# A change to a kernel

A Trainium2 kernel in raw Bass. Each change is traced through the code before it is run; then its result is given, and at the end why.

## The inputs

From the reference program:

~~~python
D_MODEL = 1024
BATCH = 1
SEQ = 256
DEPTH = 1
HEAD_DIM = 64
FOX_HEADS = 4
MLA_HEADS = 6
DIL_HEADS = 6
MLA_Q_RANK = 384
MLA_KV_RANK = 256
MLA_NOPE_DIM = 64
MLA_ROPE_DIM = 32
MLA_QK_DIM = MLA_NOPE_DIM + MLA_ROPE_DIM
MLA_V_DIM = 64
ROT_DIM = HEAD_DIM // 4
ROPE_THETA = 500000.0
DILATED_PATTERNS = ((128, 1), (512, 4), (2048, 16))
Q_BLOCK = 128
FOX_WIDTH = FOX_HEADS * HEAD_DIM
MLA_WIDTH = MLA_HEADS * MLA_V_DIM
DIL_WIDTH = DIL_HEADS * HEAD_DIM
MIX_WIDTH = FOX_WIDTH + MLA_WIDTH + DIL_WIDTH
MEM_TOKENS = 256
MEM_HEADS = 4
MEM_WIDTH = MEM_HEADS * HEAD_DIM
N_EXPERTS = 32
TOP_K = 4
D_EXPERT = 1024
SWIGLU_ALPHA = 1.702
SWIGLU_LIMIT = 7.0
MOE_CHUNK = 512
RMS_EPS = 1e-6
IN_SPLIT_SIZES = (FOX_WIDTH, FOX_WIDTH, FOX_WIDTH, FOX_HEADS,
                  MLA_Q_RANK, MLA_KV_RANK, MLA_ROPE_DIM,
                  DIL_WIDTH, DIL_WIDTH, DIL_WIDTH)
IN_SPLIT_POINTS = tuple(int(v) for v in np.cumsum(IN_SPLIT_SIZES)[:-1])
~~~

The reference program's inputs, by name, type and shape:

~~~text
x: float32 [1, 256, 1024]
mem: float32 [1, 256, 1024]
positions: int32 [1, 256]
g_mix: float32 [1, 1024]
w_in: float32 [1, 1024, 2596]
b_forget: float32 [1, 4]
g_qa: float32 [1, 64]
g_ka: float32 [1, 64]
g_cq: float32 [1, 384]
g_ckv: float32 [1, 256]
w_uq: float32 [1, 384, 576]
w_ukv: float32 [1, 256, 768]
g_qb: float32 [1, 96]
g_kb: float32 [1, 96]
g_qc: float32 [1, 64]
g_kc: float32 [1, 64]
g_group: float32 [1, 1024]
w_out: float32 [1, 1024, 1024]
g_xmem: float32 [1, 1024]
g_mem: float32 [1, 1024]
w_mq: float32 [1, 1024, 256]
w_mkv: float32 [1, 1024, 512]
g_qm: float32 [1, 64]
g_km: float32 [1, 64]
w_mo: float32 [1, 256, 1024]
g_ffn: float32 [1, 1024]
w_router: float32 [1, 1024, 32]
b_router: float32 [1, 32]
w_e1: float32 [1, 32, 1024, 2048]
b_e1: float32 [1, 32, 2048]
w_e2: float32 [1, 32, 1024, 1024]
b_e2: float32 [1, 32, 1024]
~~~

## The kernel

This version passes the check below. Parts that the changes do not touch are left out, as marked.

~~~python
import itertools
import math
import numpy as np
import concourse.bass as bass
from concourse import mybir
F32 = mybir.dt.float32
I32 = mybir.dt.int32
ALU = mybir.AluOpType
ACT = mybir.ActivationFunctionType
AX = mybir.AxisListType
P = 128
D = 1024
T = 256
NT = T // P
KC = D // P
# ... lines 16 to 24 left out
E = 32
F = 1024
SLOTS = 64
MAX_ROUNDS = T // SLOTS
# ... lines 29 to 42 left out
U_OF = {n: u for u, n in enumerate(UNIT_NAMES)}
W1_ROWS, W2_ROWS = 4, 8
W1_UNITS, W2_UNITS = KC // W1_ROWS, F // P // W2_ROWS
W1_HALVES, W2_HALVES = 2 * W1_UNITS, 2 * W2_UNITS
UNIT = 2 * F * W1_ROWS
# ... lines 48 to 53 left out
B_W1, B_W2, B_SCAT, B_GATHER, B_HID = 0, 2, 3, 5, 6
def build(nc, x, mem, positions, g_mix, w_in, b_forget, g_qa, g_ka, g_cq, g_ckv, w_uq, w_ukv,
          g_qb, g_kb, g_qc, g_kc, g_group, w_out, g_xmem, g_mem, w_mq, w_mkv, g_qm, g_km,
          w_mo, g_ffn, w_router, b_router, w_e1, b_e1, w_e2, b_e2, out):
    base = 16512
    def at(name, shape, off, dt=F32):
        return nc.alloc_sbuf_tensor_at(name, shape, dt, offset=base + off)
    ring = [at(f"ring{k}", [P, UNIT], 32768 * a) for k, a in enumerate((0, 1, 3, 4, 2))]
    win = {n: at(f"w_in_{n}", [P, KC, b - a], o) for n, (a, b, o) in CHUNKS.items()}
    cqT = at("cq_T", [P, 3, T], 61568)
    ckvT = at("ckv_T", [P, 2, T], 96256)
    wmkv = at("w_mkv_sb", [P, KC, 512], 0)
    wout = at("w_out_sb", [P, KC, D], 16384)
    mlaT = at("mla_T", [P, 2, MLA_H, T], 65536)
    dilT = at("dil_T", [P, 2, 3, T], 77824)
    Vb = at("mla_v", [P, NT, MLA_H, HD], 83968)
    QKb = at("mla_qk", [P, 2, NT, MLA_H, QK], 87040)
    sq = at("squares", [P, 2304], 87040)
    proj = at("proj", [P, NT, IN_W], 98304)
    smalls = at("small_gains", [P, 1096], 119104)
    NBs = at("mask_bias", [P, 2, 384], 123488)
    g_rows = at("gain_rows", [3 * KC, P], 126560)
    gmix_row = at("gain_mix_rows", [KC, P], 127136)
    gmix = at("gain_mix", [P, KC], 127072)
    PT2 = at("probs_T_2", [P, 2, 384], 93184)
    foxT = at("fox_T", [P, 2, 2, T], 126560)
    wukv = at("w_ukv_sb", [P, 2, MLA_H * 128], 131072)
    memx = at("mem_sb", [P, NT, D], 131072)
# ... lines 82 to 88 stand in the diff
    KVm = at("mem_kv", [P, NT, 512], 151552)
    memT = at("mem_kT", [P, 2, T], 155648)
    forget = at("forget_sums", [P, 2, T], 157696)
    SQ = at("head_squares", [P, 2, 3, T], 157696)
    qsq = at("mem_q_squares", [P, 2, T], 157696)
    qmT = at("mem_qT", [P, 2, T], 159744)
    omT = at("mem_oT", [P, 2, T], 161792)
    junk_x2 = at("squares_row", [P, D], 157696)
    Z = 163840
    X = at("x_sb", [P, NT, D], Z)
    H = at("h_sb", [P, NT, D], Z + 8192)
    OT = at("heads_T", [P, KC, T], Z + 8192)
    b1T = at("b1_T", [P, E, 16], Z + 16384)
    hot = at("hot_slot", [P, NT, SLOTS], Z + 18432)
    hotg = at("hot_gate", [P, NT, P], Z + 18944)
    hotT = at("hot_gate_T", [P, T], Z + 19968)
    spread = at("ident_folded", [P, E], Z + 18944)
    spread8 = at("ident_columns", [P, 2], Z + 19072)
    x2_slope = at("root_slope", [P, 1], Z + 19104)
    rank_iota = at("rank_iota", [P, SLOTS], Z + 19200)
# ... lines 109 to 115 left out
    ident = at("ident", [P, P], Z + 23744)
# ... lines 117 to 126 left out
                  ("b_forget", b_forget)]
    small_at = 0
    for n_, a_ in small_list:
        w_ = a_.shape[-1]
        SG[n_] = late_smalls[:, small_at:small_at + w_] if small_at < 160 else smalls[:, small_at - 160:small_at - 160 + w_]
        small_at += w_
    O = Z + 29824
    hT = at("h_T", [P, KC, T], O)
    SCR = at("scratch", [P, 2560], O + 8192)
    Sb, Pb, PTb = (SCR[:, 768 * k:768 * k + 768].rearrange("p (b n) -> p b n", b=2) for k in range(3))
    Pm = at("mem_probs", [P, NT, 4 * T], O + 8192)
    junk_x1 = Pm[:, 1, :]
    rt = at("route", [P, 8, NT, 36], O + 8192)
    gate_twice = at("gate_twice", [P, NT, 3 * E], O + 10496)
    Hs = at("hidden", [P, F], O)
    xgT = at("xg_T", [P, KC // 2, 2, SLOTS], O + 4096)
    xg = at("xg_rows", [P, D // 2], O + 6144)
    glu = at("glu", [P, KC // 2, 2, SLOTS], O + 8192)
# ... lines 145 to 150 stand in the diff
    PS = nc.alloc_psum_tensor("banks", [P, 8, 512], F32)
    sems = {}
    def S(name):
        if name not in sems:
            sems[name] = nc.alloc_semaphore(name)
        return sems[name]
    V, G, A, TE = nc.vector, nc.gpsimd, nc.scalar, nc.tensor
    REQ = {"x": 2, "latents": 4, "fox": 16, "mla": 24, "mem": 2, "dil": 24, "mem_k": 8,
           "x1_0": 1, "x1_1": 1, "x2_0": 1, "x2_1": 1}
    NREQ = sum(REQ.values())
    REQ_AT = dict(zip(REQ, itertools.accumulate(REQ.values(), initial=0)))
    REQ_NO = {n: k for k, n in enumerate(REQ)}
    def cols_of(kind, name):
        a = kind * NREQ + REQ_AT[name]
        return stat[:, a:a + REQ[name]]
    o = 4 * NREQ
    rowmax, rowsum, rowinv = stat[:, o:o + 4], stat[:, o + 4:o + 12], stat[:, o + 12:o + 16]
# ... lines 168 to 208 left out
    def row_cols(q):
        a = P * W1_ROWS * (q // W1_ROWS) + q % W1_ROWS
        return slice(a, a + W1_ROWS * (P - 1) + 1, W1_ROWS)
    def hidden_cols(q, par):
        return slice(2 * q + par, 2 * q + par + W2_ROWS * (P - 1) + 1, W2_ROWS)
    class Banks:
        def __init__(self, first):
            self.first, self.n = first, 0
        def next(self):
            self.n += 1
            return PS[:, self.first + (self.n - 1) % 4, :]
    made, turned_no, left_no = {}, {}, {}
    def bank_of(name):
        return PS[:, 4 + (made[name] - 1) % 4, :]
# ... lines 223 to 227 left out
    def _(pe):
        product, turn = Banks(4), Banks(0)
        held = [None] * 4
        def into(name, release=None):
            bank = product.next()
            made[name] = product.n
# ... lines 234 to 241 left out
        def turn_blocks(name, blocks, rows=P):
            bank = turn.next()
            turned_no[name] = turn.n
            if turn.n > 4:
                pe.wait_ge(S("turned_out"), turn.n - 4)
            for k, src in enumerate(blocks):
                ins = TE.transpose(bank[0:rows, P * k:P * k + P], src, ident[:])
            ins.then_inc(S("turned"), 1)
        def keep_busy(n):
            pe.wait_ge(S("turned_out"), turn.n - 3)
            for _ in range(n):
                TE.matmul(PS[:, turn.n % 4, 0:P], ident[:], ident[:], start=True, stop=True)
# ... lines 254 to 256 left out
        def multiply(name, lhs, rhs, n):
            bank = into(name)
            for c in range(n):
                l, r = lhs(c), rhs(c)
                ins = TE.matmul(bank[:, 0:r.shape[-1]], l, r, start=(c == 0), stop=(c == n - 1))
# ... lines 262 to 268 left out
        def scores(*names):
            banks = [into("score_" + name) for name in names]
            for a, b, q0, n in ((0, 128, 0, P), (128, 384, P, 2 * P)):
                for name, bank in zip(names, banks):
                    q, k = ATT[U_OF[name]][0:2]
                    ins = TE.matmul(bank[:, a:b], q[:, q0:q0 + P], k[:, 0:n],
# ... lines 275 to 277 left out
            if names[0][0] == "f":
                pe.wait_ge(S("mm_out"), left_no["cum"])
                for a, b, q0, n in ((0, 128, 0, P), (128, 384, P, 2 * P)):
                    for name, bank in zip(names, banks):
                        r = slice(E * U_OF[name], E * U_OF[name] + E)
                        ins = TE.matmul(bank[:, a:b], forget[r, 0, q0:q0 + P], forget[r, 1, 0:n], start=False, stop=a > 0)
# ... lines 284 to 289 left out
        def values(p):
            pe.wait_ge(S("turned_out"), turned_no["p_" + PAIRS[p][1]])
            bank = into(f"values{p}", [("v_left", 2 * p + 2)])
            for a, c, at_, (first_, last_) in ((0, 0, 0, (True, True)), (P, 0, P, (True, False)), (2 * P, 1, P, (False, True))):
                for par, name in enumerate(PAIRS[p]):
                    u = U_OF[name]
                    ins = TE.matmul(bank[64 * par:64 * par + 64, at_:at_ + P], ATT[u][2][c], probs_T(u)[:, a:a + P],
                                    start=first_, stop=last_)
            ins.then_inc(S("mm_done"), 1)
        def group_sums(g):
# ... lines 300 to 302 left out
            for t in range(NT):
                ins = TE.matmul(bank[:, t:t + 1], SQ[:, s, 0, t * P:(t + 1) * P], U[:, 2, 0:1], start=True, stop=True)
# ... lines 305 to 313 left out
        for _ in range(4):
            TE.matmul(PS[:, 3, 0:P], ident[:], ident[:], start=True, stop=True)
        pe.wait_ge(S("g_mix_in"), 16)
        bank = turn.next()
        turned_no["gmix"] = turn.n
        TE.transpose(bank[:, 0:KC], gmix_row[:], ident[0:KC, 0:KC]).then_inc(S("turned"), 1)
        pe.wait_ge(S("x0_in"), 16)
        turn_rows("x", X, 0)
        def latent_q(t, part):
            if part == 0:
                into(f"cq{t}")
            for c in range(4 * part, 4 * part + 4):
                ins = TE.matmul(bank_of(f"cq{t}")[:, 0:Q_RANK], rows(t)(c), win["cq"][:, c, :], start=(c == 0),
# ... lines 327 to 329 left out
        pe.wait_ge(S("turned_out"), turned_no["x01"])
# ... lines 331 to 336 left out
        pe.wait_ge(S("turned_out"), turned_no["x11"])
# ... lines 338 to 341 left out
        bank = turn.next()
        turned_no["gains"] = turn.n
        pe.wait_ge(S("turned_out"), turn.n - 4)
        TE.transpose(bank[:, 0:3 * KC], g_rows[:], ident[0:3 * KC, 0:3 * KC]).then_inc(S("turned"), 1)
# ... lines 346 to 355 left out
        pe.wait_ge(S("turned_out"), turned_no["ckv"])
# ... lines 357 to 371 left out
        def forget_sums():
# ... lines 373 to 375 left out
            TE.matmul(bank[:, 0:P], logs[0], U[:, 0, :], start=True, stop=True)
            TE.matmul(bank[:, P:2 * P], logs[0], U[:, 2, :], start=True, stop=False)
            TE.matmul(bank[:, P:2 * P], logs[1], U[:, 0, :], start=False, stop=True).then_inc(S("mm_done"), 1)
        into("cum")
        pe.wait_ge(S("w_in_qc_in"), 16)
        bank = into("qc0")
        for c in range(KC):
            if c == KC - 1:
                forget_sums()
            ins = TE.matmul(bank[:, 0:384], rows(0)(c), win["qc"][:, c, :], start=(c == 0), stop=(c == KC - 1))
        ins.then_inc(S("mm_done"), 1)
        pe.wait_ge(S("turned_out"), turned_no["fox1"])
# ... lines 388 to 403 left out
        pe.wait_ge(S("turned_out"), turned_no["mla12"])
# ... lines 405 to 420 left out
        pe.wait_ge(S("turned_out"), turned_no["mem01"])
# ... lines 422 to 424 left out
        pe.wait_ge(S("turned_out"), turned_no["mem11"])
# ... lines 426 to 435 left out
        pe.wait_ge(S("turned_out"), turned_no["dil1b"])
# ... lines 437 to 467 left out
        def queries(t):
            bank = into(f"q{t}", [("q_left", t + 1)])
            for j in range(2):
                for c in range(KC):
                    if j == 0 and c % 4 == 0:
                        pe.wait_ge(S("turned_out"), turned_no[f"x1_{t}{c // 4}"])
                    ins = TE.matmul(bank[:, P * j:P * j + P], wmq[:, c, P * j:P * j + P], hT[:, c, t * P:(t + 1) * P],
                                    start=(c == 0), stop=(c == KC - 1))
            ins.then_inc(S("mm_done"), 1)
        def query_sums(t):
            pe.wait_ge(S("q_squared"), t + 1)
            bank = into(f"ss{t}")
            for j in range(2):
                ins = TE.matmul(bank[:, j:4:2], qsq[:, j, t * P:(t + 1) * P], halves, start=True, stop=True)
            ins.then_inc(S("mm_done"), 1)
        def mem_scores(t):
            pe.wait_ge(S("q_left"), t + 1)
            banks = [into(f"s{par}{t}", [("mem_exped", 4 * t + 2 * par + 2)]) for par in range(2)]
            for j in range(2):
                for par in range(2):
                    r = 64 * par
                    ins = TE.matmul(banks[par][:, T * j:T * j + T], qmT[r:r + 64, j, t * P:(t + 1) * P],
# ... lines 490 to 496 left out
        def mem_values(t):
            pe.wait_ge(S("turned_out"), turned_no[f"pm{t}1"])
            bank = into(f"o{t}", [("o_left", t + 1)])
            for j in range(2):
                for c in range(2):
                    for par in range(2):
                        a = 256 + 64 * (2 * j + par)
                        b = 512 * par + 256 * j + P * c
                        ins = TE.matmul(bank[64 * par:64 * par + 64, P * j:P * j + P], KVm[:, c, a:a + 64],
                                        H[:, t, b:b + P], start=(c == 0), stop=(c == 1))
# ... lines 507 to 511 left out
        def route(t):
            bank = turn.next()
            turned_no[f"parts{t}"] = turn.n
            pe.wait_ge(S("turned_out"), turn.n - 4)
            for half in range(2):
                pe.wait_ge(S("turned_out"), turned_no[f"x2_{t}{half}"])
                for k in range(4):
                    c = 4 * half + k
                    ins = TE.matmul(bank[E * k:E * k + E, 0:P], router_w[:, c, :], hT[:, c, t * P:(t + 1) * P],
                                    start=(half == 0), stop=(half == 1))
            ins.then_inc(S("turned"), 1)
        def logits(t):
            bank = into(f"router{t}")
            pe.wait_ge(S("turned_out"), turned_no[f"parts{t}"])
            TE.matmul(bank[:, 0:E], parts[:, t, :], spread[:], start=True, stop=True).then_inc(S("mm_done"), 1)
        merge("d", 0, 0)
        merge("d", 0, 1)
        merge("d", 1, 0)
        turn_x("x1_", "wd", 0)
        merge("d", 1, 1)
        pe.wait_ge(S("w_mq_scaled"), 1)
        queries(0)
        turn_x("x1_", "wd", 1)
# ... lines 535 to 547 stand in the diff
        pe.wait_ge(S("w_mo_in"), 16)
        mem_values(0)
        mem_out(0, 0)
        mem_out(0, 1)
        turn_probs(1)
        turn_x_half("x2_", "mo", 0, 0)
        mem_values(1)
        turn_x_half("x2_", "mo", 0, 1)
        mem_out(1, 0)
        pe.wait_ge(S("router_scaled"), 1)
        route(0)
        mem_out(1, 1)
        turn_x_half("x2_", "mo", 1, 0)
        logits(0)
        turn_x_half("x2_", "mo", 1, 1)
        route(1)
        logits(1)
        mask = rt[:, 5]
        keep_busy(5)
        bank = into("ranks")
        pe.wait_ge(S("mask_ready"), 1)
        TE.matmul(bank[:, 0:E], U[:, 1, :], mask[:, 0, 0:E], start=True, stop=True)
        TE.matmul(bank[:, E:2 * E], U[:, 2, :], mask[:, 0, 0:E], start=True, stop=False)
        pe.wait_ge(S("mask_ready"), 2)
        TE.matmul(bank[:, E:2 * E], U[:, 1, :], mask[:, 1, 0:E], start=False, stop=True).then_inc(S("mm_done"), 1)
        bank = into("count", [("counted", 1)])
# ... lines 574 to 589 stand in the diff
                                    H[:, t, 512 * h:512 * h + 512], start=(t == 0), stop=(t == NT - 1))
            ins.then_inc(S("gathered"), 1)
        def turn_gathered(i):
            pe.wait_ge(S("xg_out"), i + 1)
            for q in range(KC // 2):
                ins = TE.transpose(PS[:, B_GATHER, P * q:P * q + P], xg[:, row_cols(q)], ident[:])
            ins.then_inc(S("xg_turned"), 1)
        def turn_hot(i):
            pe.wait_ge(S("added"), NT * (i + 1))
            pe.wait_ge(S("hotg_made"), i + 1)
            for t in range(NT):
                ins = TE.transpose(PS[:, B_SCAT, t * P:(t + 1) * P], hotg[:, t, :], ident[:])
            ins.then_inc(S("hot_turned"), 1)
        def scatter(i, t, first=B_SCAT):
            pe.wait_ge(S("hotT_out"), i + 1)
            pe.wait_ge(S("y_out"), i + 1)
            if t and first == B_SCAT:
                pe.wait_ge(S("added"), NT * (i + 1) + t)
            for h in range(2):
                a = SLOTS * h
                ins = TE.matmul(PS[:, first + h, :], hotT[a:a + SLOTS, t * P:(t + 1) * P], Ys[a:a + SLOTS, :],
                                start=True, stop=True)
            ins.then_inc(S("scattered"), 1)
        def give_biases(t):
            if t:
                pe.wait_ge(S("added"), t)
            else:
                pe.wait_ge(S("gateT_out"), 1)
                pe.wait_ge(S("b2_in"), 32)
                pe.wait_ge(S("counted"), 1)
            for b in range(2):
                r = slice(64 * b, 64 * b + E)
                ins = TE.matmul(PS[:, B_SCAT + b, :], rt_gateT[r, t * P:(t + 1) * P], b2s[r, :], start=True, stop=True)
            ins.then_inc(S("scattered"), 1)
        def multiply_w1(i, units, c):
            u, j = c // W1_ROWS, c % W1_ROWS
            slot, loads, halved = units(u)
            if j == 0:
# ... lines 628 to 634 stand in the diff
            left = xgT[:, c % 4, c // 4, :]
            for b in range(2):
                for h in range(2):
                    ins = TE.matmul(PS[SLOTS * h:SLOTS * h + SLOTS, B_W1 + b, :], left,
                                    ring[slot][:, 2 * F * j:2 * F * j + 2 * F]
                                    .rearrange("p (m r) -> p m r", r=16)[:, 64 * b:64 * b + 64, 8 * h:8 * h + 8],
                                    start=(c == 0), stop=(c == KC - 1))
            if j % 2:
                ins.then_inc(S("w1_used"), 1)
        def multiply_w2(i, units, pair, last=False):
            for c in (2 * pair, 2 * pair + 1):
                slot, loads, halved = units(0)
                if c == 0:
                    pe.wait_ge(S(f"landed{slot}"), 16 * loads)
                elif last and (c % 2 == 0 or c == KC - 1):
                    pe.wait_ge(S(f"last_landed{c}"), 16)
                elif c == KC // 2:
                    pe.wait_ge(S(f"rest_landed{slot}"), 16 * halved)
                if c == 0:
                    pe.wait_ge(S("act_ready"), i + 1)
                    if not (isinstance(i, int) and i == 0):
                        pe.wait_ge(S("y_out"), i)
                for h in range(2):
                    ins = TE.matmul(PS[SLOTS * h:SLOTS * h + SLOTS, B_W2, :], actT[:, c % 4, c // 4, :],
# ... lines 659 to 662 left out
        def turn_hidden(i):
            pe.wait_ge(S("hidden_out"), i + 1)
            if not (isinstance(i, int) and i == 0):
                pe.wait_ge(S("lin_summed"), i)
            for par in range(2):
                for q in range(KC // 2):
                    ins = TE.transpose(PS[:, B_HID + par, P * q:P * q + P],
                                       Hs[:, hidden_cols(q, par)], ident[:])
# ... lines 671 to 675 left out
        def step(g, q, end=False):
            i = GROUP * g + (2 + q)
            w1, w2 = (of_group(g, n, 3 if end else 2) for n in (PER_STEP * q, PER_STEP * q + W1_UNITS))
            for c in range(KC):
                multiply_w1(i, w1, c)
                if c == AT_TURN:
                    turn_hot(i - 2)
                if c in AT_SCATTER:
                    scatter(i - 2, AT_SCATTER.index(c))
                if c == AT_GATHER and not end:
                    gather(i + 1)
                if c == AT_GATHER_TURN and not end:
                    turn_gathered(i + 1)
            if end:
                turn_hidden(i)
            for k in range(KC // 2):
                multiply_w2(i - 1, w2, k)
                if end and k == 1:
                    turn_hot(i - 1)
                elif k == AT_HIDDEN:
                    turn_hidden(i)
# ... lines 697 to 705 stand in the diff
            if c == AT_GATHER:
                gather(1)
            if c == AT_GATHER_TURN:
                turn_gathered(1)
        give_biases(0)
        for c in range(KC):
            multiply_w1(1, first(2), c)
            if c == 1:
                pe.wait_ge(S("more_known"), 1)
                turn_hidden(0)
            if c == AT_GATHER:
                gather(2)
            if c == AT_GATHER_TURN:
                turn_gathered(2)
        for k in range(KC // 2):
            multiply_w2(0, first(4), k)
            if k == 0:
# ... lines 723 to 743 left out
    def _(sp):
# ... lines 745 to 758 left out
        sp.wait_ge(S("mm_done"), made["qk1"])
        sp.dma_start(wmkv[:], w_mkv[0].rearrange("(c p) n -> p c n", p=P)).then_inc(S("w_mkv_in"), 16)
        sp.wait_ge(S("mm_done"), made["ukv11"])
        sp.dma_start(memx[:], mem[0].rearrange("(t p) d -> p t d", p=P)).then_inc(S("mem_in"), 16)
        sp.wait_ge(S("mm_done"), made["kc1"])
        sp.dma_start(wout[:], w_out[0].rearrange("(c p) n -> p c n", p=P)).then_inc(S("w_out_in"), 16)
        def load_w1(e, u, slot):
            sp.dma_start(ring[slot][:], w1_v[e, u]).then_inc(S(f"landed{slot}"), 16)
        def load_w1_half(e, u, half, slot):
            a = slice(HALF * half, HALF * half + HALF)
            sp.dma_start(ring[slot][:, a], w1_v[e, u, :, a]).then_inc(S(f"{('', 'rest_')[half]}landed{slot}"), 16)
        def load_w2(e, slot):
            sp.dma_start(ring[slot][:], w2_v[e]).then_inc(S(f"landed{slot}"), 16)
        def load_w2_half(e, half, slot):
            a = slice(HALF * half, HALF * half + HALF)
            sp.dma_start(ring[slot][:, a], w2_v[e, :, a]).then_inc(S(f"{('', 'rest_')[half]}landed{slot}"), 16)
        w1_v = w_e1[0].rearrange("e (c p j) n -> e c p (j n)", p=P, j=W1_ROWS)
        w2_v = w_e2[0].rearrange("e (p j) n -> e p (j n)", j=W2_ROWS)
        sp.wait_ge(S("mm_done"), made["vc1"])
        load_w1_half(0, 1, 1, 1)
        sp.wait_ge(S("turned"), turned_no["mem11"])
        sp.dma_start(wmq[:], w_mq[0].rearrange("(c p) n -> p c n", p=P)).then_inc(S("w_mq_in"), 16)
        sp.wait_ge(S("turned"), turned_no["dil1b"])
        sp.dma_start(wmo[:], w_mo[0].rearrange("(c p) n -> p c n", p=P)).then_inc(S("w_mo_in"), 16)
        sp.dma_start(router_w[:], w_router[0].rearrange("(c p) n -> p c n", p=P)).then_inc(S("router_in"), 16)
# ... lines 784 to 801 stand in the diff
        sp.wait_ge(S("rows_gained"), 2 * NT)
        load_w1_half(1, 1, 1, 3)
        def wait_used(g, n):
            i = GROUP * g + (2 + n // PER_STEP)
            r = n % PER_STEP
            if r < W1_UNITS:
                sp.wait_ge(S("w1_used"), W1_HALVES * i + 2 * (r + 1))
            else:
                sp.wait_ge(S("w2_used"), W2_HALVES * i)
        def load_group(g, first=False, end=False):
            for n in range(PER_STEP * GROUP):
                i = GROUP * g + (2 + n // PER_STEP)
                r, slot = n % PER_STEP, n % RING
                if first and n < RING:
                    for half in range(2):
                        if n < 2 * W1_UNITS:
                            sp.wait_ge(S("w1_used"), 2 * n + half + 1)
                        else:
# ... lines 820 to 822 left out
                        else:
                            load_w2_half(i - 1, half, slot)
# ... lines 825 to 830 left out
                if end and n // PER_STEP == GROUP - 1:
                    for half in range(2):
                        if r < W1_UNITS:
                            load_w1_half(w1_e, r, half, slot)
                        else:
                            load_w2_half(w2_e, half, slot)
                elif r < W1_UNITS:
# ... lines 838 to 856 left out
    def _(pool):
# ... lines 858 to 862 left out
        link(G.memset(ident[:], 0.0))
        G.affine_select(out=ident[:], in_=ident[:], pattern=[[-1, P]], compare_op=ALU.not_equal, fill=1.0,
# ... lines 865 to 947 left out
        pool.wait_ge(S("turned_out"), turned_no["gains"])
# ... lines 949 to 955 left out
        G.iota(iota[:], pattern=[[0, 2], [1, SLOTS]], base=0, channel_multiplier=0,
               allow_small_or_imprecise_dtypes=True)
        G.iota(rank_iota[:], pattern=[[1, SLOTS]], base=1, channel_multiplier=0, allow_small_or_imprecise_dtypes=True)
# ... lines 959 to 962 left out
        for t in range(NT):
            for half in range(2):
                a = slice(512 * half, 512 * half + 512)
                pool.wait_ge(S("mm_out"), left_no[f"mo{t}{half}"])
                G.tensor_tensor(H[:, t, a], X[:, t, a], gain0[:, a], ALU.mult).then_inc(S("rows_gained"), 1)
        pool.wait_ge(S("tables_clear"), 1)
        pool.wait_ge(S("tables_made"), 1)
        def hot_for_gather(i):
            pool.wait_ge(S("gathered"), i)
            G.tensor_copy(pick[:, 0, :], slot_of[:, :, bass.ds(i, 1)].rearrange("p t a -> p (t a)"))
            pool.drain()
            for t in range(NT):
                ins = G.tensor_scalar(hot[:, t, :], iota[:, 0:SLOTS], pick[:, 0, t:t + 1], y2[t],
                                      ALU.is_equal, ALU.mult)
            ins.then_inc(S("hot_made"), 1)
# ... lines 978 to 998 left out
    def _(act):
        turned = Banks(0)
        squares_n = [0]
        act.dma_start(gmix_row[:], g_mix[0].rearrange("(c p) -> c p", p=P)).then_inc(S("g_mix_in"), 16)
        for k, g in enumerate((g_group, g_xmem, g_ffn)):
# ... lines 1004 to 1006 left out
        def leave(name, out_ap, k, cols, rows=P):
            src = turned.next()
            assert turned.n == turned_no[name]
            act.wait_ge(S("turned"), turned.n)
            A.copy(out_ap, src[0:rows, 0:cols] if k is None else
                   src[0:rows, 0:cols].rearrange("p (a b) -> p a b", a=k)).then_inc(S("turned_out"), 1)
        def square(name, pieces):
# ... lines 1014 to 1017 left out
            for out_ap, in_ap, col in pieces:
                ins = A.activation(out_ap, in_ap, ACT.Square, accum_out=col) if col is not None else \
                    A.activation(out_ap, in_ap, ACT.Square)
            ins.then_inc(S("squared"), 1)
        def turned_rows(name, t):
            for half in range(2):
                leave(f"{name}{t}{half}", hT[:, 4 * half:4 * half + 4, t * P:(t + 1) * P], 4, 512)
        scored = [0]
        def p_leaves(name):
            u = U_OF[name]
            freed = probs_T_freed(u)
            if freed is not None:
                act.wait_ge(S("mm_done"), made[f"values{freed}"])
            leave("p_" + name, probs_T(u), None, 384)
        def values_leave(p):
# ... lines 1033 to 1035 left out
            act.wait_ge(S("mm_done"), made[f"values{p}"])
            A.activation(OT[:, p, :], src_, ACT.Copy, scale=ggroup[:, p:p + 1]).then_inc(S("v_left"), 1)
            if g == "d" and p == first_:
                act.wait_ge(S("mm_done"), made["sums_f"])
            A.activation(SQ[:, "fmd".index(g) % 2, p - first_, :], src_, ACT.Square).then_inc(S("v_left"), 1)
        def exps(name):
# ... lines 1042 to 1044 left out
            for t, (a, b) in enumerate([(0, cols - 256), (cols - 256, cols)]):
                c = 2 * (u % 2) + t
                ins = A.activation(Pb[:, u % 2, a:b], Sb[:, u % 2, a:b], ACT.Exp, bias=rowmax[:, c:c + 1],
                                   accum_out=rowsum[:, 2 * (u % 4) + t:2 * (u % 4) + t + 1])
            ins.then_inc(S("exped"), 1)
        leave("gmix", gmix[:], None, KC)
# ... lines 1051 to 1053 left out
        for _ in range(2 * NT):
            turned.next()
# ... lines 1056 to 1059 left out
        A.activation(rope[:, 5], rope[:, 3], ACT.Sin, scale=0.5)
        A.activation(rope[:, 4], rope[:, 3], ACT.Sin).then_inc(S("sines"), 1)
        src = turned.next()
        act.wait_ge(S("turned"), turned_no["gains"])
        act.wait_ge(S("turned_out"), turned_no["x11"])
        A.copy(ggroup, src[:, 0:KC])
        A.copy(gcol[:].rearrange("p k c -> p (k c)"), src[:, KC:3 * KC]).then_inc(S("turned_out"), 1)
# ... lines 1067 to 1074 left out
        for t in range(NT):
            leave(f"cq{t}", cqT[:, :, t * P:(t + 1) * P], 3, Q_RANK)
        leave("ckv", ckvT[:], 2, 512)
# ... lines 1078 to 1082 left out
        leave("fox0", foxT[:, 0], 2, 512)
        leave("fox1", foxT[:, 1], 2, 512)
        act.wait_ge(S("forget_abs"), 1)
        A.activation(fe, fe, ACT.Exp, scale=-1.0).then_inc(S("forget_exped"), 1)
        act.wait_ge(S("forget_exped"), 1)
        A.activation(fe, fe, ACT.Ln, bias=1.0).then_inc(S("forget_log"), 1)
        act.wait_ge(S("mem_in"), 16)
        square("mem", [(H[:, t, :], memx[:, t, :], cols_of(0, "mem")[:, t:t + 1]) for t in range(NT)])
# ... lines 1091 to 1099 left out
        for w in range(2):
            for pair in range(3):
                leave(f"mla{w}{pair}", mlaT[0:QK, w, 2 * pair:2 * pair + 2, :], 2, 512, QK)
# ... lines 1103 to 1115 left out
        act.wait_ge(S("mm_done"), made["vc1"])
# ... lines 1117 to 1126 left out
        for w in range(2):
            leave(f"dil{w}a", dilT[:, w, 0:2, :], 2, 512)
            leave(f"dil{w}b", dilT[:, w, 2, :], None, 256)
# ... lines 1130 to 1144 left out
        leave("mem_kT", memT[:], 2, 512)
# ... lines 1146 to 1148 left out
        def query_squares(t):
            act.wait_ge(S("q_left"), t + 1)
            A.activation(qsq[:, :, t * P:(t + 1) * P], qmT[:, :, t * P:(t + 1) * P],
                         ACT.Square).then_inc(S("q_squared"), 1)
        def mem_exps(t):
            act.wait_ge(S("probs_scaled"), t + 1)
            for par in range(2):
                for j in range(2):
                    k = 4 * t + 2 * par + j
                    A.activation(Pm[:, t, 512 * par + T * j:512 * par + T * j + T],
                                 bank_of(f"s{par}{t}")[:, T * j:T * j + T], ACT.Exp, bias=q_bias[:, k:k + 1],
                                 scale=q_y[:, k:k + 1], accum_out=q_sum[:, k:k + 1]).then_inc(S("mem_exped"), 1)
        def probs_leave(t):
            for par in range(2):
                leave(f"pm{t}{par}", H[:, t, 512 * par:512 * par + 512], None, 512)
        def square_row(name, t, last, junk_row):
            act.wait_ge(S("mm_out"), left_no[last])
            square(name, [(junk_row, X[:, t, :], cols_of(0, name))])
        act.wait_ge(S("mm_done"), made["wd01"])
        turned_rows("x1_", 0)
        square_row("x1_0", 0, "wd01", junk_x1)
        query_squares(0)
        act.wait_ge(S("mm_done"), made["wd11"])
        turned_rows("x1_", 1)
        square_row("x1_1", 1, "wd11", junk_x1)
        def o_leaves(t):
            act.wait_ge(S("mm_done"), made[f"o{t}"])
            A.copy(omT[:, :, t * P:(t + 1) * P],
# ... lines 1177 to 1183 stand in the diff
        probs_leave(1)
        square_row("x2_0", 0, "mo01", junk_x2[:])
        o_leaves(1)
        act.wait_ge(S("mm_done"), made["q1"])
        turned_rows("x2_", 0)
        leave("parts0", parts[:, 0, :], None, P)
        act.wait_ge(S("squared"), squares_n[0])
        for half in range(2):
            act.wait_ge(S("mm_out"), left_no[f"mo1{half}"])
            ins = A.activation(junk_x2[:, 512 * half:512 * half + 512], X[:, 1, 512 * half:512 * half + 512], ACT.Square,
                               accum_out=x2_half[:, half:half + 1])
            if half == 1:
                ins.then_inc(S("squared"), 1)
            leave(f"x2_1{half}", hT[:, 4 * half:4 * half + 4, P:2 * P], 4, 512)
        leave("parts1", parts[:, 1, :], None, P)
        act.wait_ge(S("logits_ready"), 1)
        for t in range(NT):
            ins = A.activation(rt[:, 4, t, 0:E], rt[:, 0, t, 0:E], ACT.Exp, bias=rt[:, 2, t, 0:1])
        ins.then_inc(S("gates_exped"), 1)
        def gates_leave():
            act.wait_ge(S("gates_turned"), 1)
            A.copy(rt_gateT[0:3 * E, :], PS[0:3 * E, B_HID, 0:T]).then_inc(S("gateT_out"), 1)
        def xg_leaves(i):
            act.wait_ge(S("gathered"), i + 1)
            if not (isinstance(i, int) and i == 0):
                act.wait_ge(S("xg_turned"), i)
            A.copy(xg[:], PS[:, B_GATHER, :]).then_inc(S("xg_out"), 1)
        def xgT_leaves(i):
            act.wait_ge(S("xg_turned"), i + 1)
            if not (isinstance(i, int) and i == 0):
                act.wait_ge(S("w1_used"), W1_HALVES * i)
            A.copy(xgT[:].rearrange("p q h s -> p (q h s)"), PS[:, B_GATHER, :]).then_inc(S("xgT_out"), 1)
        def hidden_leaves(i):
            act.wait_ge(S("w1_used"), W1_HALVES * (i + 1))
            if not (isinstance(i, int) and i == 0):
                act.wait_ge(S("hidden_turned"), i)
            A.copy(Hs[:], PS[:, B_W1:B_W1 + 2, :].rearrange("p b n -> p (b n)")).then_inc(S("hidden_out"), 1)
        def gate_leaves(i):
            act.wait_ge(S("glu_ready"), i + 1)
            if not (isinstance(i, int) and i == 0):
                act.wait_ge(S("act_ready"), i)
            A.activation(sig[:], glu[:], ACT.Sigmoid, scale=ALPHA).then_inc(S("sig_ready"), 1)
        def y_leaves(i):
            act.wait_ge(S("w2_used"), W2_HALVES * (i + 1))
            act.wait_ge(S("scattered"), NT * (i + 1))
            A.copy(Ys[:], PS[:, B_W2, :]).then_inc(S("y_out"), 1)
# ... lines 1230 to 1237 stand in the diff
        xgT_leaves(1)
        gate_leaves(0)
        xg_leaves(2)
        hidden_leaves(1)
        xgT_leaves(2)
        nn = act.value_load(more_i[0:1, 0:1], min_val=0, max_val=sum(MORE)) + E
        with act.Fori(2, nn - 1) as i:
            y_leaves(i - 2)
            gate_leaves(i - 1)
            hot_leaves(i - 2)
            xg_leaves(i + 1)
            hidden_leaves(i)
            xgT_leaves(i + 1)
        y_leaves(nn - 3)
        gate_leaves(nn - 2)
        hot_leaves(nn - 3)
        hidden_leaves(nn - 1)
# ... lines 1255 to 1260 left out
    def _(dve):
# ... lines 1262 to 1275 left out
        def take(name):
            bank = product.next()
            assert made[name] == product.n
# ... lines 1279 to 1339 left out
        def score(name):
# ... lines 1341 to 1350 left out
            for t, (a, e) in enumerate([(0, cols - 256), (cols - 256, cols)]):
# ... lines 1352 to 1361 left out
        def values(p):
            product.next()
# ... lines 1364 to 1380 left out
        dve.wait_ge(S("turned_out"), turned_no["gmix"])
        for t in range(NT):
            for half in range(2):
                n = turned_no[f"x{t}{half}"]
                dve.wait_ge(S("turned"), n)
                V.tensor_tensor(hT[:, 4 * half:4 * half + 4, t * P:(t + 1) * P],
                                PS[:, (n - 1) % 4, :].rearrange("p (c n) -> p c n", c=4),
                                gmix[:, 4 * half:4 * half + 4].unsqueeze(2).to_broadcast([P, 4, P]),
                                ALU.mult).then_inc(S("turned_out"), 1)
# ... lines 1390 to 1392 left out
        link(V.tensor_reduce(spread[:], ident[:].rearrange("p (g e) -> p e g", e=E), AX.X, ALU.add))
# ... lines 1394 to 1406 left out
        link(V.scalar_tensor_tensor(out=r, in0=kf, scalar=-c1, in1=ang, op0=ALU.mult, op1=ALU.add))
        link(V.scalar_tensor_tensor(out=r, in0=kf, scalar=-c2, in1=r, op0=ALU.mult, op1=ALU.add))
        link(V.scalar_tensor_tensor(out=r, in0=kf, scalar=-c3, in1=r, op0=ALU.mult, op1=ALU.add))
# ... lines 1410 to 1436 left out
        link(V.scalar_tensor_tensor(out=gk[:], in0=SG["g_km"], scalar=HD ** -0.5, in1=SG["g_qm"],
                                    op0=ALU.mult, op1=ALU.mult))
# ... lines 1439 to 1634 left out
        product.next()
# ... lines 1636 to 1642 left out
        product.next()
# ... lines 1644 to 1652 left out
        link(V.scalar_tensor_tensor(out=rank[:, :, 0:E], in0=b[:, 0:2 * E].rearrange("p (t e) -> p t e", t=NT),
                                    scalar=1.0, in1=mask[:, :, 0:E], op0=ALU.add, op1=ALU.mult))
        dve.sem_inc(S("mm_out"), 1)
        dve.wait_ge(S("tables_clear"), 1)
        for t in range(NT):
            ins = V.tensor_scalar(hot[:, t, :], rank_iota[:], rank[:, t, 0:1], y2[t], ALU.is_equal, ALU.mult)
        ins.then_inc(S("hot_made"), 1)
        V.tensor_scalar(slot_of[:, :, 0:E], rank[:, :, 0:E], -1.0, None, ALU.add)
        V.tensor_scalar(rt[:, 2, :, 0:1], top[:, :, 4:5], -1.0, None, ALU.mult).then_inc(S("logits_ready"), 1)
        for r in range(1, MAX_ROUNDS):
            V.tensor_scalar(slot_of[:, :, E * r:E * r + E], rank[:, :, 0:E], -1.0 - SLOTS * r, None, ALU.add)
        dve.wait_ge(S("gates_exped"), 1)
        link(V.tensor_tensor(ex[:, :, 0:E], ex[:, :, 0:E], mask[:, :, 0:E], ALU.mult))
        link(V.tensor_reduce(rt[:, 2, :, 8], ex[:, :, 0:E], AX.X, ALU.add))
        link(V.reciprocal(rt[:, 2, :, 9], rt[:, 2, :, 8]))
        V.tensor_tensor(gate[:, :, 0:E], ex[:, :, 0:E], rt[:, 2, :, 9:10].to_broadcast([P, NT, E]),
                        ALU.mult).then_inc(S("gate_ready"), 1)
        dve.wait_ge(S("gate_ready"), 1)
        V.tensor_copy(gate_twice[:, :, 0:E], gate[:, :, 0:E])
        V.tensor_copy(gate_twice[:, :, 2 * E:], gate[:, :, 0:E]).then_inc(S("gates_doubled"), 1)
        for r in range(MAX_ROUNDS):
            ins = V.tensor_copy(gate_of[:, :, E * r:E * r + E], gate[:, :, 0:E])
        ins.then_inc(S("tables_made"), 1)
        most = rt[:, 2, 0, 12:20]
        b = take("count")
        V.tensor_reduce(most[:, 0:1], b[:, 0:E], AX.X, ALU.max).then_inc(S("counted"), 1)
        dve.wait_ge(S("counted"), 1)
        for r in range(1, MAX_ROUNDS):
            ins = V.tensor_scalar(most[:, r:r + 1], most[:, 0:1], SLOTS * r + 0.5, float(MORE[r]), ALU.is_gt, ALU.mult)
        link(ins)
        link(V.tensor_tensor(most[:, 4:5], most[:, 1:2], most[:, 2:3], ALU.add))
        link(V.tensor_tensor(most[:, 4:5], most[:, 4:5], most[:, 3:4], ALU.add))
        V.tensor_copy(more_i, most[:, 4:5])
        V.tensor_scalar(more_groups, most[:, 4:5], 1.0 / GROUP, None, ALU.mult).then_inc(S("more_known"), 1)
        def add(i, t, first=B_SCAT):
            dve.wait_ge(S("scattered"), NT * (i + 1) + t + 1)
            V.tensor_tensor(X[:, t, :], X[:, t, :], PS[:, first:first + 2, :].rearrange("p b n -> p (b n)"),
                            ALU.add).then_inc(S("added"), 1)
        def glu_sum(i):
            bias = [b1T[:, bass.ds(i % E, 1), par:16:2].rearrange("p a (h q) -> p (a q) h", h=2).unsqueeze(3)
                    .to_broadcast([P, KC // 2, 2, SLOTS]) for par in range(2)]
            hidden = [PS[:, B_HID + par, :].rearrange("p (q h s) -> p q h s", q=KC // 2, h=2) for par in range(2)]
            n = i + 1
            dve.wait_ge(S("hidden_turned"), n)
            V.tensor_tensor(glu[:], hidden[0], bias[0], ALU.add).then_inc(S("glu_summed"), 1)
            V.tensor_tensor(lin[:], hidden[1], bias[1], ALU.add).then_inc(S("lin_summed"), 1)
            dve.wait_ge(S("glu_summed"), n)
            V.tensor_scalar(glu[:], glu[:], LIMIT, None, ALU.min).then_inc(S("glu_ready"), 1)
            dve.wait_ge(S("lin_summed"), n)
            V.tensor_scalar(lin[:], lin[:], LIMIT, -LIMIT, ALU.min, ALU.max).then_inc(S("lin_ready"), 1)
            dve.wait_ge(S("lin_ready"), n)
            dve.wait_ge(S("glu_ready"), n)
            V.scalar_tensor_tensor(out=lin[:], in0=lin[:], scalar=1.0, in1=glu[:], op0=ALU.add,
                                   op1=ALU.mult).then_inc(S("glu_lin_ready"), 1)
        def activate(i):
            n = i + 1
            dve.wait_ge(S("sig_ready"), n)
            dve.wait_ge(S("glu_lin_ready"), n)
# ... lines 1711 to 1717 stand in the diff
        nn = dve.value_load(more_i[0:1, 0:1], min_val=0, max_val=sum(MORE)) + E
        with dve.Fori(2, nn) as i:
            glu_sum(i - 1)
            activate(i - 1)
            for t in range(NT):
                add(i - 2, t)
        glu_sum(nn - 1)
        activate(nn - 1)
        for t in range(NT):
            add(nn - 2, t)
        for t in range(NT):
            dve.wait_ge(S("added"), NT * nn)
            dve.wait_ge(S("scattered"), NT * nn + t + 1)
            first = (B_SCAT, B_W1)[t]
            for half in range(2):
                a = slice(512 * half, 512 * half + 512)
                V.tensor_tensor(X[:, t, a], X[:, t, a], PS[:, first + half, :], ALU.add).then_inc(S("half_done"), 1)
    block.__exit__(None, None, None)
_INS = ["x", "mem", "positions", "g_mix", "w_in", "b_forget", "g_qa", "g_ka", "g_cq", "g_ckv", "w_uq", "w_ukv",
        "g_qb", "g_kb", "g_qc", "g_kc", "g_group", "w_out", "g_xmem", "g_mem", "w_mq", "w_mkv", "g_qm", "g_km",
        "w_mo", "g_ffn", "w_router", "b_router", "w_e1", "b_e1", "w_e2", "b_e2"]
_OUTS = [((1, T, D), "float32")]
def kernel(**inputs):
# ... lines 1741 to 1750 left out
    for i, (shape, dtype) in enumerate(_OUTS):
# ... lines 1752 to 1757 left out
~~~

## The check

Each version is built for the chip and then run in the instruction-level simulator with its race detector on. The run must end, and the outputs must be finite and agree with the reference within bounds. A version can fail by a data race, a semaphore race, a deadlock, NaN or inf, wrong values, a read of memory that it has not written, or a refusal by the build. The simulator fills memory that was never written with NaN and refuses most reads of bytes that still belong to an earlier tile.

## Change 1, to the kernel above

~~~diff
--- before.py
+++ after.py
@@ -82,7 +82,6 @@
     wmq = at("w_mq_sb", [P, KC, 256], 131072)
     wuq = at("w_uq_sb", [P, 3, MLA_H * QK], 139264)
     rtmp = at("rope_tmp", [P, 2, 2, MLA_H, ROPE], 139264)
-    b1s = at("b1_rows", [E, 2 * F], 81920)
     wmo = at("w_mo_sb", [P, 2, D], 139264)
     rope = at("rope_tab", [P, 8, NT, 16], 146176)
     gain0 = at("gains", [P, D], 147456)
@@ -145,6 +144,7 @@
     lin = at("lin", [P, KC // 2, 2, SLOTS], O + 10240)
     sig = at("sig", [P, KC // 2, 2, SLOTS], O + 12288)
     actT = at("act_T", [P, KC // 2, 2, SLOTS], O + 14336)
+    b1s = at("b1_rows", [P, 2 * F // 4], O + 12288)
     Ys = at("y_sb", [P, D // 2], O + 16384)
     b2s = at("b2_sb", [P, D // 2], O + 16384)
     rt_gateT = at("gate_T", [P, T], Z + 24256)
@@ -535,13 +535,6 @@
         query_sums(0)
         mem_scores(0)
         queries(1)
-        pe.wait_ge(S("b1_in"), 16)
-        bank = turn.next()
-        turned_no["b1"] = turn.n
-        pe.wait_ge(S("turned_out"), turn.n - 4)
-        for k in range(16):
-            ins = TE.transpose(bank[:, E * k:E * k + E], b1s[:, k:k + 16 * (P - 1) + 1:16], ident[0:E, 0:E])
-        ins.then_inc(S("turned"), 1)
         turn_probs(0)
         query_sums(1)
         mem_scores(1)
@@ -574,16 +567,33 @@
         assert product.n % 4 in (0, 1), product.n
         TE.matmul(bank[:, 0:E], U[:, 2, :], mask[:, 0, 0:E], start=True, stop=False)
         TE.matmul(bank[:, 0:E], U[:, 2, :], mask[:, 1, 0:E], start=False, stop=True).then_inc(S("mm_done"), 1)
-        keep_busy(4)
+        keep_busy(2)
         def turn_gates():
             pe.wait_ge(S("gates_doubled"), 1)
             for t in range(NT):
                 ins = TE.transpose(PS[0:3 * E, B_HID, P * t:P * t + P], gate_twice[:, t, :], ident[:])
             ins.then_inc(S("gates_turned"), 1)
+        def gather_first():
+            pe.wait_ge(S("hot_made"), 1)
+            made["first_bank"] = 3 if turn.n % 4 == 2 else 2
+            for half, bank, name in ((0, B_GATHER, "first_gathered"), (1, made["first_bank"], "gathered")):
+                for t in range(NT):
+                    for h in range(2):
+                        a = 512 * h + 256 * half
+                        ins = TE.matmul(PS[SLOTS * h:SLOTS * h + SLOTS, bank, 0:256], hot[:, t, :], H[:, t, a:a + 256],
+                                        start=(t == 0), stop=(t == NT - 1))
+                ins.then_inc(S(name), 1)
+        def turn_first():
+            pe.wait_ge(S("xg_out"), 1)
+            for q in range(KC // 2):
+                ins = TE.transpose(PS[:, made["first_bank"] if q // 2 else B_GATHER, P * (q % 2):P * (q % 2) + P],
+                                   xg[:, row_cols(q)], ident[:])
+                if q == 1:
+                    ins.then_inc(S("first_half_turned"), 1)
+            ins.then_inc(S("xg_turned"), 1)
         def gather(i):
             pe.wait_ge(S("hot_made"), i + 1)
-            if not (isinstance(i, int) and i == 0):
-                pe.wait_ge(S("xgT_out"), i)
+            pe.wait_ge(S("xgT_out"), i)
             for t in range(NT):
                 for h in range(2):
                     ins = TE.matmul(PS[SLOTS * h:SLOTS * h + SLOTS, B_GATHER, :], hot[:, t, :],
@@ -628,7 +638,9 @@
                 pe.wait_ge(S(f"landed{slot}"), 16 * loads)
             if j == W1_ROWS // 2:
                 pe.wait_ge(S(f"rest_landed{slot}"), 16 * halved)
-            if c == 0:
+            if isinstance(i, int) and i == 0 and c in (0, 2):
+                pe.wait_ge(S("xgT_half_out" if c == 0 else "xgT_out"), 1)
+            elif c == 0:
                 pe.wait_ge(S("xgT_out"), i + 1)
                 if not (isinstance(i, int) and i == 0):
                     pe.wait_ge(S("hidden_out"), i)
@@ -697,9 +709,8 @@
         pe.wait_ge(S("turned_out"), turn.n)
         pe.wait_ge(S("mm_out"), len(left_no))
         pe.wait_ge(S("rows_gained"), 2 * NT)
-        gather(0)
-        keep_busy(2)
-        turn_gathered(0)
+        gather_first()
+        turn_first()
         turn_gates()
         for c in range(KC):
             multiply_w1(0, first(0), c)
@@ -784,18 +795,18 @@
         sp.wait_ge(S("mm_done"), made["mem_v1"])
         load_w1_half(0, 0, 0, 0)
         sp.wait_ge(S("mm_done"), made["values7"])
-        sp.dma_start(b1s[:], b_e1[0]).then_inc(S("b1_in"), 16)
         for half in range(2):
             load_w1_half(1, 0, half, 2)
-        load_w2_half(0, 0, 4)
+        for half in range(2):
+            load_w2_half(0, half, 4)
         sp.wait_ge(S("mm_done"), made["wd11"])
         load_w1_half(0, 0, 1, 0)
         load_w1_half(0, 1, 0, 1)
-        sp.wait_ge(S("turned"), turned_no["b1"])
-        load_w2_half(0, 1, 4)
         sp.wait_ge(S("turned"), turned_no["pm11"])
         for h in range(2):
             sp.dma_start(b2s[64 * h:64 * h + E, :], b_e2[0, :, 512 * h:512 * h + 512]).then_inc(S("b2_in"), 16)
+        for b in range(4):
+            sp.dma_start(b1s[E * b:E * b + E, :], b_e1[0, :, 512 * b:512 * b + 512]).then_inc(S("b1_in"), 16)
         sp.wait_ge(S("mm_done"), made["mo11"])
         load_w1_half(1, 1, 0, 3)
         sp.wait_ge(S("squared"), REQ_NO["x2_1"] + 1)
@@ -1177,7 +1188,6 @@
                    bank_of(f"o{t}")[:, 0:2 * P].rearrange("p (j n) -> p j n", j=2)).then_inc(S("o_left"), 1)
         mem_exps(0)
         query_squares(1)
-        leave("b1", b1T[:].rearrange("p e k -> p k e"), 16, 512)
         probs_leave(0)
         o_leaves(0)
         mem_exps(1)
@@ -1230,8 +1240,14 @@
         def hot_leaves(i):
             act.wait_ge(S("hot_turned"), i + 1)
             A.copy(hotT[:], PS[:, B_SCAT, 0:T]).then_inc(S("hotT_out"), 1)
-        xg_leaves(0)
-        xgT_leaves(0)
+        for half, name in enumerate(("first_gathered", "gathered")):
+            act.wait_ge(S(name), 1)
+            ins = A.copy(xg[:, 256 * half:256 * half + 256], PS[:, (B_GATHER, made["first_bank"])[half], 0:256])
+        ins.then_inc(S("xg_out"), 1)
+        for half, name in enumerate(("first_half_turned", "xg_turned")):
+            act.wait_ge(S(name), 1)
+            A.copy(xgT[:, 2 * half:2 * half + 2].rearrange("p q h s -> p (q h s)"),
+                   PS[:, (B_GATHER, made["first_bank"])[half], 0:256]).then_inc(S(("xgT_half_out", "xgT_out")[half]), 1)
         gates_leave()
         xg_leaves(1)
         hidden_leaves(0)
@@ -1711,7 +1727,11 @@
             if not (isinstance(i, int) and i == 0):
                 dve.wait_ge(S("w2_used"), W2_HALVES * i)
             V.tensor_tensor(actT[:], lin[:], sig[:], ALU.mult).then_inc(S("act_ready"), 1)
+        dve.wait_ge(S("b1_in"), 64)
+        V.transpose(b1T[:].rearrange("p e k -> p k e"),
+                    b1s[:].rearrange("p (a k) -> p k a", k=16)).then_inc(S("b1_turned"), 1)
         add(-1, 0)
+        dve.wait_ge(S("b1_turned"), 1)
         glu_sum(0)
         activate(0)
         add(-1, 1)
~~~

### Trace

1. Hunks in order.
- H1: `b1s` [E, 2F] at 81920 is removed.
- H2: `b1s` [P, 512] is added at O+12288, the offset of `sig`.
- H3: the PE wait on `b1_in`, the turn slot "b1" and its 16 transposes are removed.
- H4: `keep_busy(4)` becomes 2; `gather_first` and `turn_first` are added (banks 5 and `first_bank`; `first_gathered`, `first_half_turned`); `gather` always waits on `xgT_out`.
- H5: `multiply_w1(0, ..)` waits on `xgT_half_out` at c=0 and on `xgT_out` at c=2.
- H6: `gather(0)`, `keep_busy(2)`, `turn_gathered(0)` give way to the two new functions.
- H7: SP loads both w2 halves into slot 4 early; `b1s` comes in four DMAs after `pm11`.
- H8: `leave("b1")` is removed.
- H9: ACT evacuates `xg` and `xgT` in halves.
- H10: DVE waits `b1_in` >= 64, transposes `b1s` into `b1T`, waits `b1_turned`.

2. Turn numbering (H3, H8). PE drops one `turn.next()` and ACT drops one `turned.next()`, so `assert turned.n == turned_no[name]` stays consistent. The removed wait `turned_out >= turn.n - 4` is repeated by the next `turn_blocks`. The `b1_in` wait guarded only `b1s`.

3. Space and old readers of `b1s` (H2, H7). It takes 2048 bytes from O+12288, the size of `sig`, so nothing grows. `Pm` spans O+8192 to O+16384, and `Pm[:, 1, :]` spans O+12288 to O+16384. Can the DMA overwrite live probabilities? SP waits `turned >= turned_no["pm11"]`, the last transpose of `Pm[:, 1]`, the wait that also guards `b2s`. `rt` ends at O+10496 and `gate_twice` at O+11264, both below `b1s`. `SCR` reaches O+18432; its attention users lie in left-out lines, upstream of `wd11`, which SP has waited for.

4. `sig` against the read of `b1s`. `gate_leaves(0)` writes `sig` after `glu_ready >= 1`. That increment comes from `glu_sum(0)`, which now follows `dve.wait_ge(S("b1_turned"), 1)`. The transpose is complete first, and `b1T` is complete before its first read.

5. Values of `b1T`. Old: `b1T[p, e, k] = b1[e, 16p + k]`. New: `b1s[32b + e, j] = b1[e, 512b + j]`, viewed with j = 16a + k as [p, k, a]. The Trainium skill, "VectorE: DVE Perf Modes", states that the DVE transposes 32×32 blocks independently. Block (b, k) gives out[32b + a, k, e] = b1[e, 512b + 16a + k] = b1[e, 16(32b + a) + k]. For p=127, k=15 the index is 2047. The layout matches. Both operands are SBUF fp32, 128 by 512. The wait for 64 is the full total of four DMAs. Whether the builder accepts three-dimensional strided patterns here is not printed.

6. Slot 4 (H7). `ring[4]` has a=2: bytes 65536 to 98304; half 1 is 81920 to 98304. It is now loaded after `values7`. Tenants include `dilT` (to 83968), `Vb`, `QKb`, `sq`, `PT2`, `ckvT`. `PT2` is read by the values matmuls. 16 heads make pairs 0 to 7, so `values7` is the last. The old `b1s` load into 81920 to 90112 stood under this wait, on partitions 0 to 31 alone; the other partitions there and 90112 to 98304 add `dilT`, `Vb`, projection scratch and `PT2`, all consumed upstream of it. Each of `landed4` and `rest_landed4` still gets 16.

7. `first_bank`. `keep_busy` writes bank `turn.n % 4`; `first_bank` is 3 if that is 2, otherwise 2, so it avoids that bank. Bank 2 is B_W2, bank 3 is B_SCAT. Readers of turn banks are finished by `turned_out >= turn.n`. Bank 5: the assert puts "count" in bank 7 or 4, and "ranks", one before, in 6 or 7. Bank 5 belongs to older products under `mm_out >= len(left_no)`.

8. `gather_first` values. half 0: bank 5, columns 0:256, h=0 reads H 0:256, h=1 reads 512:768. half 1: 256:512 and 768:1024. The groups h=0 and h=1 sit on partitions 0-63 and 64-127, separate quadrants, so `start=True` of one leaves the other intact. `xg[:, 0:256]` and `xg[:, 256:512]` rebuild the old layout. `gathered` still reaches 1.

9. ACT reading bank 5 while PE writes. ACT copies half 0 after `first_gathered`, while PE writes `first_bank`, a different bank. `xg_out` hangs on the second copy only. `turn_first` then overwrites bank 5 and reads `xg`, both touched by the first copy. Does the second copy's completion cover the first? The Trainium skill, "PSUM — Partial Sum Buffer", calls the ScalarE queue strict FIFO, which speaks of queue order. The two copies are equal in size and run through one pipeline in that order, so the increment on the later one is taken to cover both. This is the weakest link.

10. `turn_first`. `row_cols(q)` for q 0..3 has a = q, step 4, across both halves of `xg`, covered by `xg_out`. q=0,1 land in bank 5 at 0 and 128; q=2,3 in `first_bank` at 0 and 128. ACT copies bank 5 after `first_half_turned` while PE may write `first_bank`. `turn_gates` writes bank 6. No shared bank. `xgT[:, 0:2]` holds 2·2·64 = 256 contiguous columns, matching 0:256.

11. `multiply_w1(0)`. `left = xgT[:, c % 4, c // 4, :]`: c=0,1 read q=0,1 after `xgT_half_out`; c=2,3 read q=2,3 after `xgT_out`; c=4..7 follow both waits. c=0 writes banks 0 and 1 while ACT may read bank 2 or 3. For i=0, c=0 the `elif` is skipped, and its `hidden_out` wait never applied to i=0. For i>=1 the path is unchanged.

12. Reuse of banks. `gather(1)` waits `xgT_out >= 1` and writes bank 5, last read by the copy that raised `xgT_half_out`, awaited at c=0. `give_biases(0)` writes banks 3 and 4, and `multiply_w2(0)` bank 2, both after c=2 passed `xgT_out`. `xgT_leaves(1)` waits `w1_used >= 4` before rewriting `xgT`. `xg_out`, `xg_turned`, `xgT_out` each stand at 1 after expert 0, as the later waits expect.

13. Shifted turn banks. Later turns move back one bank. `keep_busy` guards its bank by `turned_out >= turn.n - 3`, computed from the same counter. The dropped `keep_busy(2)` took only a wait weaker than `turned_out >= turn.n`.

14. Cycles. DVE waits on `b1_in`; SP issues those DMAs after `pm11`, which PE turns long before the expert phase. The removed SP wait on `turned_no["b1"]` leaves no stale key in the printed lines. PE and ACT alternate: gathered, `xg_out`, turned, `xgT_out`, then `gates_turned`, which needs `gates_doubled` from DVE ahead of the new wait. No cycle forms.

15. Weighing. No step reached a fault. The riskiest new access is the DMA into `b1s` over `Pm[:, 1]` and `sig`, closed by `sp.wait_ge(S("turned"), turned_no["pm11"])` and by `b1_turned` before `glu_sum(0)`. Remaining doubts are the strided DVE transpose at build and the single `xg_out` increment. The version is expected to pass.

Verdict before the run: it passes the check (chance of passing: 77 in 100).

### Result

The version passed the check. It also gave the right result on a Trainium2 chip.

## Why change 1 passed

A near version failed with a data race:

~~~text
PsumBankConflict: PSUM bank conflict (core 0): Activation READ(banks) and the earlier DVE READ(banks) both use PSUM bank 5, partitions 0-31, and nothing orders them: the earlier instruction is DVE instruction #374 and engine Activation is only synchronized with DVE instructions through #360.
Prior Instruction I-4043 : DVE TensorCopy wait:S[gathered]>=1 out=[dt.float32@xg_rows_126_set+256:[[512, 128], [1, 256]]] in=[dt.float32@banks_set+2816:[[4096, 128], [1, 256]]]  update:S[xg_rest_out]++1
Current Instruction I-3211 : ACT TensorCopy wait:S[gathered]>=1 out=[dt.float32@xg_rows_126_set:[[512, 128], [1, 256]]] in=[dt.float32@banks_set+2560:[[4096, 128], [1, 256]]]  update:S[xg_out]++1
~~~

From that version to this one (the hunks that bear on the fault; 3 others are left out):

~~~diff
--- before.py
+++ after.py
@@ -574,8 +574,25 @@
                 ins = TE.transpose(PS[0:3 * E, B_HID, P * t:P * t + P], gate_twice[:, t, :], ident[:])
             ins.then_inc(S("gates_turned"), 1)
+        def gather_first():
+            pe.wait_ge(S("hot_made"), 1)
+            made["first_bank"] = 3 if turn.n % 4 == 2 else 2
+            for half, bank, name in ((0, B_GATHER, "first_gathered"), (1, made["first_bank"], "gathered")):
+                for t in range(NT):
+                    for h in range(2):
+                        a = 512 * h + 256 * half
+                        ins = TE.matmul(PS[SLOTS * h:SLOTS * h + SLOTS, bank, 0:256], hot[:, t, :], H[:, t, a:a + 256],
+                                        start=(t == 0), stop=(t == NT - 1))
+                ins.then_inc(S(name), 1)
+        def turn_first():
+            pe.wait_ge(S("xg_out"), 1)
+            for q in range(KC // 2):
+                ins = TE.transpose(PS[:, made["first_bank"] if q // 2 else B_GATHER, P * (q % 2):P * (q % 2) + P],
+                                   xg[:, row_cols(q)], ident[:])
+                if q == 1:
+                    ins.then_inc(S("first_half_turned"), 1)
+            ins.then_inc(S("xg_turned"), 1)
         def gather(i):
             pe.wait_ge(S("hot_made"), i + 1)
-            if not (isinstance(i, int) and i == 0):
-                pe.wait_ge(S("xgT_out"), i)
+            pe.wait_ge(S("xgT_out"), i)
             for t in range(NT):
                 for h in range(2):
@@ -585,10 +602,6 @@
         def turn_gathered(i):
             pe.wait_ge(S("xg_out"), i + 1)
-            if isinstance(i, int) and i == 0:
-                pe.wait_ge(S("xg_rest_out"), 1)
             for q in range(KC // 2):
                 ins = TE.transpose(PS[:, B_GATHER, P * q:P * q + P], xg[:, row_cols(q)], ident[:])
-                if isinstance(i, int) and i == 0 and q == 1:
-                    ins.then_inc(S("first_half_turned"), 1)
             ins.then_inc(S("xg_turned"), 1)
         def turn_hot(i):
@@ -1229,8 +1241,12 @@
             act.wait_ge(S("hot_turned"), i + 1)
             A.copy(hotT[:], PS[:, B_SCAT, 0:T]).then_inc(S("hotT_out"), 1)
-        act.wait_ge(S("gathered"), 1)
-        A.copy(xg[:, 0:256], PS[:, B_GATHER, 0:256]).then_inc(S("xg_out"), 1)
-        act.wait_ge(S("first_half_turned"), 1)
-        A.copy(xgT[:, 0:2].rearrange("p q h s -> p (q h s)"), PS[:, B_GATHER, 0:256]).then_inc(S("xgT_out"), 1)
+        for half, name in enumerate(("first_gathered", "gathered")):
+            act.wait_ge(S(name), 1)
+            ins = A.copy(xg[:, 256 * half:256 * half + 256], PS[:, (B_GATHER, made["first_bank"])[half], 0:256])
+        ins.then_inc(S("xg_out"), 1)
+        for half, name in enumerate(("first_half_turned", "xg_turned")):
+            act.wait_ge(S(name), 1)
+            A.copy(xgT[:, 2 * half:2 * half + 2].rearrange("p q h s -> p (q h s)"),
+                   PS[:, (B_GATHER, made["first_bank"])[half], 0:256]).then_inc(S(("xgT_half_out", "xgT_out")[half]), 1)
         gates_leave()
         xg_leaves(1)
@@ -1674,6 +1690,4 @@
             ins = V.tensor_copy(gate_of[:, :, E * r:E * r + E], gate[:, :, 0:E])
         ins.then_inc(S("tables_made"), 1)
-        dve.wait_ge(S("gathered"), 1)
-        V.tensor_copy(xg[:, 256:512], PS[:, B_GATHER, 256:512]).then_inc(S("xg_rest_out"), 1)
         most = rt[:, 2, 0, 12:20]
         b = take("count")
~~~

The easiest place to break was the split evacuation of the first gather. The rule comes from the Trainium skill, "PSUM — Partial Sum Buffer": two engines must not touch one bank × quadrant at once, even read against read on disjoint columns. The message agrees.

The near version kept both halves in bank 5 and gave them to two engines. I-3211 is `A.copy(xg[:, 0:256], PS[:, B_GATHER, 0:256])` (offset 2560 = 5·512), and I-4043 is `V.tensor_copy(xg[:, 256:512], PS[:, B_GATHER, 256:512])` (offset 2816 = 2560 + 256). Both wait on `gathered >= 1`, and nothing orders one after the other.

This version drops the DVE copy, so ACT alone evacuates. `made["first_bank"] = 3 if turn.n % 4 == 2 else 2` gives half 1 its own bank. ACT reads bank 5 after `first_gathered` while PE writes `first_bank`, and reads `first_bank` after `gathered`.

`turn_first` repeats the split: q=0,1 go to bank 5 and q=2,3 to `first_bank`, so the read after `first_half_turned` meets no PE write in bank 5. In the near version q=2,3 went to `B_GATHER` during that read, likely a second conflict (not run to that point).

The trace in hindsight. Steps 7, 9 and 10 decided the case: each ACT read of bank 5 has PE on `first_bank` beside it. Step 15 ranked the `b1s` DMA as riskiest, while the near version broke on bank sharing.

The run settles that the build accepts the strided `V.transpose` (step 5) and that the race detector accepts one `xg_out` increment for two copies (step 9). Step 9 rested on a guess about completion order; a right result on the chip fits it without proving it.

Steps 2 and 3 rested on the left-out `turn_probs`, step 3 also on left-out users of `SCR`, and step 6 on left-out users of `sq`, `QKb` and `ckvT`.

To carry over. When a PSUM evacuation is split into halves to overlap it with other work, list for each half the bank and every engine that may touch that bank between its wait and its increment. Disjoint columns of one bank × quadrant do not separate two engines, even two readers; a second bank or a semaphore does.
